# A change to a kernel

A Trainium2 kernel in Tile for eight cores. Each change is traced through the code before it is run; then its result is given, and at the end why.

## The inputs

From the reference program:

~~~python
D_MODEL = 1024
BATCH = 1
SEQ = 256
DEPTH = 2
N_META = 16
CHUNK = 64
Q_BLOCK = 128
FRONT_PAD = Q_BLOCK - N_META
EPS = 1e-6
NEG = -1e30
ROPE_THETA = 10000.0
GROUP_W = D_MODEL // 4
GLA_HEADS = 4
GLA_DK = GROUP_W // GLA_HEADS // 2
GLA_DV = GROUP_W // GLA_HEADS
GLA_GATE_RANK = 16
GLA_TAU = 16.0
RET_HEADS = 4
RET_DK = GROUP_W // RET_HEADS
RET_DV = GROUP_W // RET_HEADS
MLA_HEADS = 4
MLA_Q_RANK = 192
MLA_KV_RANK = 64
MLA_NOPE = 64
MLA_ROPE = 32
MLA_DV = GROUP_W // MLA_HEADS
DIFF_HEADS = 4
DIFF_DK = 32
DIFF_DV = GROUP_W // DIFF_HEADS
D_FF = 2816
N_EXPERTS = 8
TOP_K = 2
D_FF_EXPERT = 3584
N_DENSE = (DEPTH + 1) // 2
N_MOE = DEPTH // 2
D_IN = sum(SPLIT_SIZES)
kernel_name = "hybrid_parallel_heads_gla_ret_mla_diff_moe"
~~~

## The kernel

This version passes the check below. Parts that the changes do not touch are left out, as marked.

~~~python
import math
import numpy as np
import ml_dtypes
from concourse import mybir, bass
F32, F16, BF = mybir.dt.float32, mybir.dt.float16, mybir.dt.bfloat16
ACT = mybir.ActivationFunctionType
ALU = mybir.AluOpType
AX = mybir.AxisListType
GROUPS = [list(range(8))]
ALL = ("core_a", "core_b", "hbm")
T, NX, NM = 272, 256, 16
CAP = 96
OFF = dict(gq=0, gk=128, gv=256, lr=512, gog=528, rq=784, rk=1040, rv=1296, rog=1552,
           cq=1808, ckv=2000, kpe=2064, dq=2096, dk=2352, dv=2608)
KB1, QB4, QB5, KB3, KB4, QB1, QB2, QB3, VB, NW = 0, 128, 256, 320, 448, 560, 688, 816, 944, 1136
# ... lines 16 to 75 left out
def kernel(tc, ins, outs):
# ... lines 77 to 90 left out
    with es:
# ... lines 92 to 96 left out
        WP = mx_es.enter_context(tc.tile_pool(name="wp", bufs=1))
        TP = mx_es.enter_context(tc.tile_pool(name="tp", bufs=1))
        def ps(shape, dt=F32, tag=None):
            if tag is None:
                tag, turn[0] = turn[0], 1 - turn[0]
            return PS[tag].tile(shape, dt, name="psb", tag="psb")
# ... lines 103 to 105 left out
        def warm(n, dep=None):
            w = ps([128, 512])
            if dep is not None:
# ... lines 109 to 113 left out
        zz = P.tile([128, 256], BF, name="zz")
        v.memset(zz[:], 0.0)
        xin = TP.tile([128, 2, 1024], BF, name="xin", tag="ta_")
        min_ = TP.tile([16, 1024], BF, name="min_", tag="mx")
        cb = P.tile([128, 640 + CAP], BF, name="cb")
        nrm = P.tile([32, 128], BF, name="nrm")
# ... lines 120 to 127 left out
        idb, on1k, bdg, on1 = cb[:, 0:128], cb[:, 128:256], cb[:, 256:384], cb[:, 384:512]
        idh = ch[:, 0:128]
        triu, iota = cb[:, 512:640], cb[:, 640:640 + CAP]
        rw = P.tile([128, 8, 8], BF, name="rw")
        def load_win(li, mid=None):
            w = WP.tile([128, 8, NW], BF, name="win", tag="win")
            src = ins["w_in"][li].rearrange("(k p) c -> p k c", p=128)
            eng = [sy, sy]
            n = [0]
            def ld(dst, col, width):
                eng[n[0] % 2].dma_start(out=w[:, :, dst:dst + width], in_=src[:, :, col])
                n[0] += 1
            def hd(name, width):
                return bass.ds(head * width + OFF[name], width)
            g.memset(w[:, :, QB2 + 64:QB2 + 96], 0.0)
            ld(QB4, slice(OFF["cq"], OFF["cq"] + 288), 288)
            ld(KB3 + 96, hd("gk", 32), 32)
            ld(KB1, hd("rk", 64), 64)
            ld(KB4 + 96, slice(OFF["lr"], OFF["lr"] + 16), 16)
            ld(KB1 + 64, hd("dk", 64), 64)
            if mid:
                mid()
# ... lines 150 to 161 stand in the diff
                cp(w[:, :, KB4 + 64 + a:KB4 + 64 + a + 16], w[:, :, KB3 + 64 + b:KB3 + 64 + b + 16])
            for a, b in ((0, 32), (32, 0)):
                cp(w[:, :, KB4 + a:KB4 + a + 32], w[:, :, KB1 + b:KB1 + b + 32])
        pin = tc.keep_in_program_order
        def prep_q(w, li):
            for a, b in ((0, 32), (32, 0)):
                pin(v.tensor_copy(w[:, :, QB2 + a:QB2 + a + 32], w[:, :, QB1 + b:QB1 + b + 32]))
        def prep_v(w, li):
            wv = w[:, :, VB + 64:VB + 128]
            wm = WP.tile([128, 8, 1], F32, name=f"wm{li}")
            pin(v.tensor_reduce(out=wm[:, :, 0], in_=wv, axis=AX.X, op=ALU.add))
            v.tensor_scalar(out=wm[:], in0=wm[:], scalar1=1 / 64, scalar2=None, op0=ALU.mult)
            pin(g.tensor_tensor(out=wv, in0=wv, in1=wm[:].to_broadcast([128, 8, 64]), op=ALU.subtract))
        def load_small(li, q):
            d = {"li": li}
            d["wg"] = WP.tile([128, 32], BF, name=f"wg{li}")
            d["sc"] = sc = WP.tile([128, 6], BF, name=f"sc{li}")
            d["uq"] = WP.tile([128, 2, 160], BF, name=f"uq{li}")
            d["ukv"] = WP.tile([64, 128], BF, name=f"ukv{li}")
            d["lv"] = WP.tile([128, 4, 32], BF, name=f"lv{li}")
# ... lines 182 to 207 left out
        def prep_lam(d):
            li = d["li"]
            lam_init = 0.8 - 0.6 * math.exp(-0.3 * li)
            lv = d["lv"]
            pr = TP.tile([128, 2, 32], F32, name="pr", tag="pr")
            pin(v.tensor_tensor(out=pr[:], in0=lv[:, 0:4:2, :], in1=lv[:, 1:4:2, :], op=ALU.mult))
            sm2 = TP.tile([128, 2], F32, name="sm2", tag="sm2")
            v.tensor_reduce(out=sm2[:], in_=pr[:], axis=AX.X, op=ALU.add)
            ee = TP.tile([128, 2], F32, name="ee", tag="ee")
            s.activation(ee[:], sm2[:], ACT.Exp)
            nl = WP.tile([128, 1], F32, name=f"nlam{li}")
            v.scalar_tensor_tensor(out=nl[:], in0=ee[:, 1:2], scalar=-lam_init, in1=ee[:, 0:1], op0=ALU.add, op1=ALU.subtract)
            d["nlam"] = nl
        cf = WP.tile([128, 1632], F16, name="cf")
        smk = WP.tile([128, 288], BF, name="smk")
        bq = P.tile([128, 128], F32, name="bq")
        def mid():
            sy.dma_start(out=cf[:, 800:1632], in_=d_f32[bass.ds(pid * 128, 128), 800:1632])
        def late():
# ... lines 227 to 233 stand in the diff
        epst = P.tile([128, 2], F32, name="epst")
        v.memset(epst[:, 0:1], 1e-6)
        v.memset(epst[:, 1:2], 192e-6)
        eps1, eps192 = epst[:, 0:1], epst[:, 1:2]
        def load_wout(li):
            wo = WP.tile([128, 4, 2, 128], BF, name=f"wo{li}")
            for t in range(4):
                sy.dma_start(out=wo[(t % 2) * 64:(t % 2) * 64 + 64, :, t // 2, :],
                             in_=ins["w_out"][li][t * 256:(t + 1) * 256, :].rearrange("(j p) c -> p j c", p=64))
            return wo
        wo, wo1 = load_wout(0), load_wout(1)
        fx = GU.tile([128, 8704], BF, name="fx", tag="fx")
# ... lines 246 to 255 left out
        gu = [GU.tile([128, 2, 8, 512], BF, name=f"gu{q}") for q in range(6)]
        def load_gu(q, gate=None, parts=(0, 1)):
            if q == 6 and len(gu) == 6:
                g6 = GU.tile([128, 8704], BF, name="g6", tag="fx")
                gu.append(g6[:, 0:8192].rearrange("p (a k c) -> p a k c", a=2, k=8))
            if gate is not None:
                for a in parts:
                    g.tensor_copy(gu[q][0:1, a, 0, 0:1], gate)
# ... lines 264 to 269 left out
        hg0 = TP.tile([128, 8, T], F16, name="hg", tag="hg")
        sq0 = TP.tile([128, 8, T], BF, name="sq", tag="sq")
        xo = TP.tile([128, 2, 128], BF, name="xo", tag="ta")
        mo_ = TP.tile([16, 128], BF, name="mo_", tag="tb")
# ... lines 274 to 278 left out
        gp0 = ps([128, 32], BF)
        pe.transpose(gp0[:], nrm[:], idb[0:32, 0:32])
        v.tensor_copy(gns[:].rearrange("p a k -> p (a k)"), gp0[:])
        for k in range(0, 8, 2):
            pt = ps([128, 2, T], BF)
# ... lines 284 to 292 left out
        prep_k(win)
# ... lines 294 to 297 left out
        def gained(h, gi, n, pool, perm=None):
            hg = pool.tile([128, 8, T], F16, name="hg", tag="hg")
            for k in range(8):
                o = hg[:, k, 0:n]
                if perm:
                    o = o.rearrange("p (f S t) -> p f S t", f=2, t=16)
                v.tensor_scalar(out=o, in0=perm(h[:, k, 0:n]) if perm else h[:, k, 0:n], scalar1=gns[:, gi, k:k + 1],
                                scalar2=None, op0=ALU.mult)
            return hg
        def squares(h, n, pool, perm=None):
            sq = pool.tile([128, 8, T], BF, name="sq", tag="sq")
            for c in range(4):
                if perm:
                    for k in (2 * c, 2 * c + 1):
                        o, a = sq[:, k, 0:n].rearrange("p (f S t) -> p f S t", f=2, t=16), perm(h[:, k, 0:n])
# ... lines 313 to 331 left out
        def allgather(src, shape, dt, name, tag, pool):
            every = pool.tile([128, 8] + shape, dt, name=name, tag=tag)
            pat = "R p a b -> S p R a b" if len(shape) == 2 else "R p a -> S p R a"
# ... lines 335 to 342 left out
        qs = WP.tile([128, 2, 144], BF, name="qs")
# ... lines 344 to 349 left out
        nxt = {}
# ... lines 351 to 359 left out
        def mixer(li, h, win, sp, wo, hname, htag, hpool):
            nq = 144 if li == 0 else 128
            man = contextlib.ExitStack()
            if li == 0:
                hg, sq = hg0, sq0
            else:
                sq = squares(h, T, TP)
                hg = gained(h, li, T, TP)
# ... lines 368 to 370 left out
            v.tensor_copy(hq[:, :, 0:128], hg[:, :, bass.ds(half * 128, 128)])
            if li == 0:
                v.tensor_copy(hq[:, :, 128:144], hg[:, :, 256:272])
                prep_small(sp)
            man.enter_context(tc.manual_schedule(engines={mybir.EngineType.PE, mybir.EngineType.DVE, mybir.EngineType.Activation}))
            sc = sp["sc"]
            gp = slice(96, 128)
            def t(shape, dt, name):
                return TP.tile(shape, dt, name=name, tag=name)
            def tt_(o, a, b, op=ALU.mult):
                v.tensor_tensor(out=o, in0=a, in1=b, op=op)
            def gt_(o, a, b, op=ALU.mult):
                g.tensor_tensor(out=o, in0=a, in1=b, op=op)
            def stt(o, a, sca, b):
                v.scalar_tensor_tensor(out=o, in0=a, scalar=sca, in1=b, op0=ALU.mult, op1=ALU.mult)
            def proj(p, off, m, q, ks=range(8)):
                for k in ks:
                    pe.matmul(p, win[:, k, off:off + m], hq[:, k, :] if q else hg[:, k, :], start=(k == 0), stop=(k == 7))
# ... lines 389 to 392 left out
            b3, ms = ps([128, T], tag=0), None
            b4, b1 = ps([128, T], tag=1), ps([128, T], tag=1)
            b78, vq9 = ps([128, 2, 256], tag=1), ps([128, 2, 256], tag=1)
            b7, b8, vq, b9 = b78[:, 0, :], b78[:, 1, :], vq9[:, 0, :], vq9[:, 1, :]
# ... lines 397 to 400 left out
            rs, rt, rq_ = t([128, T], F32, "rs"), t([128, 3], F32, "rt"), t([128, nq], F32, "rq_")
            lr, b3s = t([128, T], F16, "lr"), t([128, T], F32, "b3s")
            SKr, CKr = t([96, T], F32, "SKr"), t([64, T], F32, "CKr")
            CQr, SQr = t([64, nq], F32, "CQr"), t([64, nq], F32, "SQr")
            cs, crs = t([64, T], BF, "cs"), t([64, T], F32, "crs")
            b5s, b6s = t([128, nq], F32, "b5s"), t([64, nq], F32, "b6s")
            gm_, ga = t([128, T], F32, "gm_"), t([128, T], F32, "ga")
            tk1, tk2 = t([96, T], F32, "tk1"), t([96, T], F32, "tk2")
            km, qm = t([96, T], F16, "km"), t([96, nq], F16, "qm")
            ta, tb = t([96, nq], F32, "ta"), t([96, nq], F32, "tb")
# ... lines 411 to 420 stand in the diff
                rstd_from(ms[:, 0:T], rs[:], eps1)
                gt_(SKr[:], SK[0:96, :], rs[0:96, :])
                gt_(CKr[:], CK[0:64, :], rs[0:64, :])
            def p_b56():
                proj(b56[:, 0, 0:nq], QB4, 128, True)
                proj(b56[0:64, 1, 0:nq], QB5, 64, True)
# ... lines 427 to 440 stand in the diff
            def p_b3s():
                tt_(b3s[:], b3[:], rs[:])
                s.activation(cs[:], b3s[0:64, :], ACT.Square)
                gt_(tk1[64:96, :], b3s[64:96, :], CK[64:96, :])
                v.tensor_copy(rq_[:, 0:128], rs[:, bass.ds(half * 128, 128)])
                if li == 0:
                    v.tensor_copy(rq_[:, 128:144], rs[:, 256:272])
                gt_(CQr[:], CQ[0:64, 0:nq], rq_[0:64, :])
                gt_(SQr[:], SQ[0:64, 0:nq], rq_[0:64, :])
            def p_rt():
                for x_ in range(3):
                    mm = 128 if x_ < 2 else 16
                    pe.matmul(ms[0:mm, 272 + x_:273 + x_], rs[:, x_ * 128:x_ * 128 + mm], colk[:], start=True, stop=True)
                s.copy(rt[:, 0:2], ms[:, 272:274])
                s.copy(rt[0:16, 2:3], ms[0:16, 274:275])
            def p_cms():
                D["cms"] = cms = ps([128, T], tag=0)
                pe.matmul(cms[0:64, :], bdg[0:64, 0:64], cs[:], start=True, stop=True)
# ... lines 459 to 464 stand in the diff
                s.activation(ga[gp, :], z[gp, :], ACT.Abs, bias=sc[gp, 0:1])
            def p_ga2():
                s.activation(ga[gp, :], ga[gp, :], ACT.Exp, scale=-1.0)
                s.activation(ga[gp, :], ga[gp, :], ACT.Ln, bias=1.0)
            def p_gm():
                v.tensor_scalar(out=gm_[gp, :], in0=z[gp, :], scalar1=sc[gp, 0:1], scalar2=0.0, op0=ALU.add, op1=ALU.min)
            def p_qms():
                D["qms"] = qms = ps([128, T], tag=0)
                for i in range(2):
                    pe.matmul(qms[:, 0:nq], on1, qs[:, i, 0:nq], start=(i == 0), stop=(i == 1))
            def p_crs():
                rstd_from(D["cms"][0:64, :], crs[:], eps1[0:64])
            def p_qrs():
                D["qrs"] = qrs = t([128, nq], F32, "qrs")
                rstd_from(D["qms"][:, 0:nq], qrs[:], eps192)
            def p_scan():
                cm, cq = t([128, 273], F32, "cm"), t([128, 129], F32, "cq")
                v.tensor_tensor_scan(out=cm[gp, 257:273], data0=gm_[gp, 256:272], data1=ga[gp, 256:272], initial=0.0,
                                     op0=ALU.add, op1=ALU.subtract)
                v.tensor_copy(cm[gp, 0:1], cm[gp, 272:273])
                v.tensor_tensor_scan(out=cm[gp, 1:257], data0=gm_[gp, 0:256], data1=ga[gp, 0:256], initial=cm[gp, 272:273],
                                     op0=ALU.add, op1=ALU.subtract)
                v.tensor_copy(cq[gp, :], cm[gp, bass.ds(half * 128, 129)])
                rp, rn = t([128, 2], F32, "rp"), t([128, 2], F32, "rn")
                v.tensor_scalar(out=rp[gp, :], in0=cq[gp, 0:128:64], scalar1=1 / 16, scalar2=None, op0=ALU.mult)
                v.tensor_scalar(out=rn[gp, :], in0=cq[gp, 0:128:64], scalar1=-1 / 16, scalar2=None, op0=ALU.mult)
                D.update(cm=cm, cq=cq, rp=rp, rn=rn)
            def p_mx():
                D["mx"] = mx = t([128, 2, T], F32, "mx")
                for c in range(2):
                    v.tensor_scalar(out=mx[gp, c, :], in0=D["cm"][gp, 1:273], scalar1=D["cq"][gp, 64 * c + 64:64 * c + 65],
                                    scalar2=None, op0=ALU.max)
            def p_dec():
                cm, cq, mx, rp, rn = (D[x_] for x_ in ("cm", "cq", "mx", "rp", "rn"))
                D["kt"] = kt_ = t([128, 2, T], F32, "kt_")
                for c in range(2):
                    s.activation(mx[gp, c, :], mx[gp, c, :], ACT.Exp, scale=-1 / 16, bias=rp[gp, c:c + 1])
                    gt_(kt_[gp, c, :], b3s[gp, :], mx[gp, c, :])
                eq = t([128, nq], F32, "eq")
                for c in range(2):
                    s.activation(eq[gp, 64 * c:64 * c + 64], cq[gp, 1 + 64 * c:65 + 64 * c], ACT.Exp, scale=1 / 16, bias=rn[gp, c:c + 1])
                if li == 0:
                    s.activation(eq[gp, 128:144], cm[gp, 257:273], ACT.Exp, scale=1 / 16)
                    D["ekm"] = ekm = t([128, 16], F32, "ekm")
# ... lines 509 to 518 stand in the diff
            def p_qn():
                for i, b in enumerate((b5s, b6s)):
                    r = slice(0, 128 - 64 * i)
                    stt(qn[r, i, 0:nq], b[r, :], sc[r, 4 + i:5 + i], D["qrs"][r, :])
            def p_kn():
                D["kn"] = kn = ps([128, T], tag=1)
                pe.matmul(kn[0:64, :], sp["ukv"][:, 0:64], D["ckn"][:], start=True, stop=True)
                s.copy(km[0:64, :], kn[0:64, :])
                gt_(km[64:96, :], tk1[64:96, :], tk2[64:96, :], ALU.add)
            def p_vm():
                ckn = D["ckn"]
                vmp = ps([128, 3, 64], tag=0)
                for tt in range(2):
                    pe.matmul(vmp[:, tt, :], ckn[:, tt * 128:tt * 128 + 128], sp["ukv"][:, 64:128], start=True, stop=True)
                pe.matmul(vmp[0:16, 2, :], ckn[:, 256:272], sp["ukv"][:, 64:128], start=True, stop=True)
# ... lines 534 to 546 stand in the diff
            def p_kd():
                stt(kd[64:128, :], b1[64:128, :], 32 ** -0.5, rs[64:128, :])
            def p_qz():
                for m in range(2):
                    r = slice(64 + 32 * m, 96 + 32 * m)
                    tt_(qz[r, 1 + m, 0:nq], b7[r, 0:nq], rq_[r, :])
            def p_tk2():
                tt_(tk2[:], b4[0:96, :], SKr[:])
            def p_tk1():
                tt_(tk1[0:64, :], b1[0:64, :], CKr[:])
                gt_(rk[0:64, :], tk1[0:64, :], tk2[0:64, :], ALU.add)
            def p_rq():
                tt_(ta[0:64, :], b7[0:64, 0:nq], CQr[:])
                tt_(tb[0:64, :], b8[0:64, 0:nq], SQr[:])
# ... lines 561 to 567 stand in the diff
                else:
                    pe.matmul(sS[0:nr, 0:ncol], qz[:, m, qsl], kd[:, ksl], start=False, stop=True)
            def s_max(m, si):
                nr, ncol = segs[si][0:2]
                D["nm", m, si] = nm = t([128, 1], F32, f"nm{si}{m}")
                v.tensor_reduce(out=nm[0:nr], in_=D["S", m, si][0:nr, 0:ncol], axis=AX.X, op=ALU.max, negate=True)
            def s_exp(m, si):
                nr, ncol = segs[si][0:2]
                pr, sm = t([128, ncol], F16, f"pr{si}{m}"), t([128, 1], F32, f"sm{si}{m}")
                s.activation(pr[0:nr, :], D["S", m, si][0:nr, 0:ncol], ACT.Exp, bias=D["nm", m, si][0:nr], accum_out=sm[0:nr])
                D["p", m, si] = pr, sm
            def s_scale(m, si):
                nr = segs[si][0]
                pr, sm = D["p", m, si]
                v.reciprocal(out=sm[0:nr], in_=sm[0:nr])
                dg = t([128, 128], F16, f"dg{si}{m}")
                if m == 2:
                    v.tensor_scalar(out=dg[0:nr, 0:nr], in0=idh[0:nr, 0:nr], scalar1=sm[0:nr], scalar2=sp["nlam"][0:nr],
# ... lines 586 to 588 left out
                D["w", m, si] = pr, dg
            def d_(f, ms_=(1, 2)):
                for si in S2:
                    for m in ms_:
                        f(m, si)
            def weights(ms_):
                o = 0 if ms_[0] == 0 else 1
                wT = t([128, 2, 128], F16, f"wT{o}")
                for si in S2:
                    prs = [D["w", m, si] for m in ms_]
                    if si == 0:
# ... lines 600 to 612 left out
            def av(o_, m, va, c):
                r, wT = slice(64 * m, 64 * m + 64), D["wT", m]
                pe.matmul(o_[r, 0:nq], va[:, 2, c], wTm[:, m, 0:nq], start=True, stop=False)
                for tt in range(2):
                    pe.matmul(o_[r, 0:128], va[:, tt, c], wT[:, tt, :], start=False, stop=(tt == 1))
            def p_vs():
                for x_ in range(3):
                    p_ = D["vp"][:, x_, :] if x_ < 2 else vq[0:16, :]
                    n_ = 128 if x_ < 2 else 16
                    s.mul(vs[0:n_, x_, :], p_[:, 0:192], rt[0:n_, x_:x_ + 1])
            def decayed(kind):
                D["sT", kind] = sT = ps([128, 400], tag=0)
                if kind == 0:
                    kt_, qt = D["kt"], D["qt"]
                    for c in range(2):
                        for tt in range(2):
                            pe.matmul(sT[:, tt * 128 + c * 64:tt * 128 + c * 64 + 64], kt_[gp, c, tt * 128:tt * 128 + 128],
                                      qt[gp, c * 64:c * 64 + 64], start=True, stop=True, tile_position=(96, 0))
                        pe.matmul(sT[0:16, 256 + c * 64:320 + c * 64], kt_[gp, c, 256:272], qt[gp, c * 64:c * 64 + 64],
                                  start=True, stop=True, tile_position=(96, 0))
                    if li == 0:
                        pe.matmul(sT[0:16, 384:400], D["ekm"][gp, :], qt[gp, 128:144], start=True, stop=True, tile_position=(96, 0))
                else:
                    for tt in range(2):
                        pe.matmul(sT[:, tt * 128:tt * 128 + 128], rk[:, tt * 128:tt * 128 + 128], rq[:, 0:128], start=True, stop=True)
                    pe.matmul(sT[0:16, 256:256 + nq], rk[:, 256:272], rq[:, 0:nq], start=True, stop=True)
            def decay(kind):
                M, sT, pt = (GM, DT)[kind], D["sT", kind], ptk[kind]
                tt_(pt[:, 0:256], sT[:, 0:256], M[:, 0:256])
                tt_(pt[0:16, 256:256 + nq], sT[0:16, 256:256 + nq], M[0:16, 256:256 + nq])
            gg = t([128, nq], F32, "gg")
            def p_og():
                D["og"] = og = t([128, nq], F32, "og")
                tt_(og[:], b9[:, 0:nq], rq_[:])
                g.tensor_scalar(out=gg[:], in0=og[:], scalar1=-80.0, scalar2=None, op0=ALU.max)
            def p_gg():
                s.activation(gg[:], gg[:], ACT.Exp, scale=-1.0)
                s.activation(gg[:], gg[:], ACT.Ln, bias=1.0)
                s.activation(gg[:], gg[:], ACT.Exp, scale=-1.0)
            def p_gg2():
# ... lines 653 to 659 stand in the diff
                    pt = ptk[kind]
                    r = slice(64 * kind, 64 * kind + 64)
                    pe.matmul(o1[r, 0:nq], vs[:, 2, r], pt[:, 256:256 + nq], start=True, stop=False)
                    for tt in range(2):
                        pe.matmul(o1[r, 0:128], vs[:, tt, r], pt[:, tt * 128:tt * 128 + 128], start=False, stop=(tt == 1))
                s.activation(osq[:], o1[:, 0:nq], ACT.Square)
                tt_(gg[:], gg[:], o1[:, 0:nq])
            def p_oms():
                D["oms"] = oms = ps([128, T], tag=1)
                pe.matmul(oms[:, 0:nq], bdg, osq[:], start=True, stop=True)
            def p_ors():
                ors = t([128, nq], F32, "ga")
                rstd_from(D["oms"][:, 0:nq], ors[:], eps1)
                tt_(osend[:, 0, :], gg[:], ors[:])
            def p_o2():
                D["o2"] = o2 = ps([128, T], tag=1)
                av(o2, 1, vs, slice(128, 192))
                s.activation(dsq[rd, :], o2[rd, 0:nq], ACT.Square)
            def p_dms():
                D["dms"] = dms = ps([128, T], tag=1)
                pe.matmul(dms[rd, 0:nq], bdg[rd, rd], dsq[rd, :], start=True, stop=True)
            def p_drs():
                drs = t([128, nq], F32, "qt")
                rstd_from(D["dms"][rd, 0:nq], drs[rd, :], eps1[rd])
                stt(osend[rd, 1, :], D["o2"][rd, 0:nq], sc[rd, 2:3], drs[rd, :])
            def p_o3():
# ... lines 686 to 807 stand in the diff
            warm(3, osend[:, 0, 0:128])
            oall = allgather(osend[:], [2, nq], F16, f"oall{li}", "ta_", TP)
            dl = ps([128, T])
            for i in range(8):
                jj, t2 = i // 2, i % 2
                pe.matmul(dl[:, 0:256], wo[:, jj, t2, :], oall[:, 2 * jj:2 * jj + 2, t2, 0:128], start=(i == 0), stop=(i == 7))
            parts = [(dl[:, 0:256], slice(0, 256))]
            if li == 0:
# ... lines 816 to 823 left out
        def ffn0(h):
# ... lines 825 to 827 left out
            hg = gained(h, 2, T, TP)
# ... lines 829 to 832 left out
            for k in range(8):
                for b in range(3):
                    m = 128 if b < 2 else 96
                    for p_, w_ in zip(pgu[b], (fg, fu)):
                        pe.matmul(p_[0:m, :], w_[:, k, b * 128:b * 128 + m], hg[:, k, :], start=(k == 0), stop=(k == 7))
# ... lines 838 to 864 left out
            with tc.collective(replica_groups=GROUPS, shared_outs=[fr[:]], sems=1) as cc:
                (recv,) = cc.sems
                inc = cc.remote_dma_broadcast_einops(fr[:], fs[:], remote_sem=recv, rearrange="R p S f -> S p R f")
                cc.wait_inc(recv, inc, acquire=[fr[:]])
            pr = ps([128, T])
            for r in range(8):
                pe.matmul(pr[:], idh, fr[:, r, :], start=(r == 0), stop=(r == 7))
            h = publish([(pr[:], slice(0, T))], T, "h2", "h0", TP)
# ... lines 873 to 878 stand in the diff
        prep_q(nxt["win"], 1)
        prep_v(nxt["win"], 1)
        prep_small(nxt["sp"])
        prep_lam(nxt["sp"])
        h2 = ffn0(h1)
        load_gu(1, h2[0:1, 0, 0:1], (1,))
        h3 = mixer(1, h2, nxt["win"], nxt["sp"], wo1, "h3", "h3", P)
        load_gu(5, h3[0:1, 0, 0:1])
# ... lines 887 to 889 left out
        M = es.enter_context(tc.tile_pool(name="m", bufs=1, reuse_waits="tile"))
        wd = []
        for q in range(7):
            w_ = DP.tile([128, 4, 1024], BF, name=f"wd{q}")
            sy.dma_start(out=w_[:], in_=wds[:, q * 4:q * 4 + 4, :])
            wd.append(w_)
        hg = gained(h3, 3, NX, M, lambda a: a.rearrange("p (S f t) -> p f S t", f=2, t=16))
        sq = squares(h3, NX, M, lambda a: a.rearrange("p (S f t) -> p f S t", f=2, t=16))
        lg, tp, mst = ps([128, 2, 8]), [ps([128, 1024], F16) for _ in range(2)], ps([128, 2])
        tok = lambda a, tt: a[:, tt * 128:tt * 128 + 128]
        for tt in range(2):
            for k in range(8):
                pe.matmul(lg[:, tt, :], tok(hg[:, k, 0:NX], tt), rw[:, k, :], start=(k == 0), stop=(k == 7))
        for tt in range(2):
            for k in range(8):
                pe.transpose(tp[tt][:, k * 128:k * 128 + 128], tok(hg[:, k, 0:NX], tt), idh)
        for tt in range(2):
            for k in range(8):
                pe.matmul(mst[:, tt:tt + 1], tok(sq[:, k, 0:NX], tt), on1k[:, 0:1], start=(k == 0), stop=(k == 7))
# ... lines 909 to 912 left out
        for tt in range(2):
            v.tensor_scalar(out=lgs[:, tt, :], in0=lg[:, tt, :], scalar1=rt[:, tt:tt + 1], scalar2=None, op0=ALU.mult)
        for tt in range(2):
            s.mul(hnT[:, tt, :], tp[tt][:], rt[:, tt:tt + 1])
        m8 = M.tile([128, 2, 8], F32, name="m8")
        for tt in range(2):
            v.max(m8[:, tt, :], lgs[:, tt, :])
# ... lines 920 to 923 left out
        mkb = M.tile([128, 2], BF, name="mkb")
# ... lines 925 to 947 left out
        fnb = M.tile([128, 256], BF, name="fnb")
# ... lines 949 to 951 left out
        def expert_pass(n):
# ... lines 953 to 955 left out
            for tt in range(2):
                v.tensor_scalar(out=oh[:, tt, :], in0=iota, scalar1=pz[:, tt:tt + 1], scalar2=mk[:, tt, :],
                                op0=ALU.is_equal, op1=ALU.mult)
            xg = M.tile([128, 8, CAP], F16, name="xg", tag="xg")
            for a in range(2):
                gp_ = ps([128, 4, CAP])
                for k in range(4):
                    c = (a * 4 + k) * 128
                    for tt in range(2):
                        pe.matmul(gp_[:, k, :], hnT[:, tt, c:c + 128], oh[:, tt, :], start=(tt == 0), stop=(tt == 1))
# ... lines 966 to 970 left out
            for tt in range(2):
                pe.transpose(op_[:, tt, :], oh[:, tt, :], idh)
            oT = M.tile([CAP, 2, 128], F16, name="oT", tag="oT")
            v.tensor_copy(oT[:], op_[:])
            hid = M.tile([128, 28, CAP], BF, name="hid", tag="hidm")
# ... lines 976 to 994 left out
            for c in range(2):
                for tt in range(2):
                    cp_ = ps([128, 512])
                    pe.matmul(cp_[:], oT[:, tt, :], ys[:, c, :], start=True, stop=True)
                    m_ = mo[:, tt, c * 512:c * 512 + 512]
                    if n:
                        v.scalar_tensor_tensor(out=m_, in0=cp_[:], scalar=gt[:, tt, :], in1=m_, op0=ALU.mult, op1=ALU.add)
                    elif tt:
                        v.tensor_scalar(out=m_, in0=cp_[:], scalar1=gt[:, tt, :], scalar2=None, op0=ALU.mult)
                    else:
                        s.mul(m_, cp_[:], gt[:, tt, :])
# ... lines 1006 to 1010 left out
        mr = M.tile([128, 2, 1024], F16, name="mr", tag="hg")
        with tc.collective(replica_groups=GROUPS, shared_outs=[mr[:]], sems=1) as cc:
            (recv,) = cc.sems
            inc = cc.remote_dma_broadcast_einops(mr[:], mo[:], remote_sem=recv, rearrange="R (S t) f n -> S (R t) f n")
# ... lines 1015 to 1025 left out
        fsq = M.tile([128, 256], BF, name="fsq", tag="hidm")
# ... lines 1027 to 1032 left out
        fo = M.tile([128, 256], BF, name="fo")
        v.scalar_tensor_tensor(out=fo[:], in0=fin[:], scalar=frs[:], in1=fnb[:], op0=ALU.mult, op1=ALU.mult)
        fa = M.tile([128, 8, 256], BF, name="fa", tag="sq")
        with tc.collective(replica_groups=GROUPS, shared_outs=[fa[:]], sems=1) as cc:
            (recv,) = cc.sems
            inc = cc.remote_dma_broadcast_einops(fa[:], fo[:], remote_sem=recv, repeat="R p n -> S p R n")
# ... lines 1039 to 1042 left out
~~~

## The check

Each version is built for the chip and then run in the instruction-level simulator with its race detector on. The run must end, and the outputs must be finite and agree with the reference within bounds. A version can fail by a data race, a semaphore race, a deadlock, NaN or inf, wrong values, a read of memory that it has not written, or a refusal by the build. The simulator fills memory that was never written with NaN and refuses most reads of bytes that still belong to an earlier tile. Tile gives a tile its slot at its first write; tiles of one tag take their slots in the order in which the code first writes them, while other ready work may be reordered; a deadlock over slots is found when the kernel is built.

## Change 1, to the kernel above

~~~diff
--- before.py
+++ after.py
@@ -150,12 +150,16 @@
             ld(QB1, hd("rq", 64), 64)
             ld(QB1 + 64, hd("dq", 64), 64)
             ld(QB2 + 96, hd("gq", 32), 32)
-            ld(VB + 64, hd("rv", 64), 64)
-            ld(VB, hd("gv", 64), 64)
-            ld(VB + 128, hd("dv", 64), 64)
-            ld(QB3, hd("gog", 64), 64)
-            ld(QB3 + 64, hd("rog", 64), 64)
-            return w
+            def more(gate=None):
+                if gate is not None:
+                    for c in (VB, QB3, VB + 64, VB + 128, QB3 + 64):
+                        g.tensor_copy(w[0:1, 0, c:c + 1], gate)
+                ld(VB + 64, hd("rv", 64), 64)
+                ld(VB, hd("gv", 64), 64)
+                ld(VB + 128, hd("dv", 64), 64)
+                ld(QB3, hd("gog", 64), 64)
+                ld(QB3 + 64, hd("rog", 64), 64)
+            return w, more
         def prep_k(w):
             cp = v.tensor_copy
             for a, b in ((0, 16), (16, 0)):
@@ -227,7 +231,8 @@
             sy.dma_start(out=cf[:, 0:800], in_=d_f32[bass.ds(pid * 128, 128), 0:800])
             sy.dma_start(out=smk[:], in_=d_sm[bass.ds(pid * 128, 128), :])
         sp = load_small(0, g)
-        win = load_win(0, mid)
+        win, more = load_win(0, mid)
+        more()
         late()
         DT, GM = cf[:, 0:400], cf[:, 400:800]
         CK, SK, CQ, SQ = cf[:, 800:1072], cf[:, 1072:1344], cf[:, 1344:1488], cf[:, 1488:1632]
@@ -411,10 +416,6 @@
             rk, rq = kd, qz[:, 0, :]
             msc = 96 ** -0.5
             D = {}
-            def p_k():
-                for k in range(8):
-                    for b, off, m in ((b3, KB3, 128), (b4, KB4, 112), (b1, KB1, 128)):
-                        proj(b[0:m, :], off, m, False, (k,))
             def p_ms():
                 for k in range(8):
                     pe.matmul(ms[:, 0:T], on1k, sq[:, k, 0:T], start=(k == 0), stop=(k == 7))
@@ -427,14 +428,15 @@
             def p_b78():
                 proj(b78[:, 0, 0:nq], QB1, 128, True)
                 proj(b78[:, 1, 0:nq], QB2, 128, True)
-            def p_v():
-                D["vp"] = vp = ps([128, 2, 256], tag=0)
+            def p_vq():
                 for k in range(8):
                     pe.matmul(vq[0:16, 0:192], hg[:, k, 256:272], win[:, k, VB:VB + 192], start=(k == 0), stop=(k == 7))
-                for tt in range(2):
-                    for k in range(8):
-                        pe.matmul(vp[:, tt, 0:192], hg[:, k, tt * 128:tt * 128 + 128], win[:, k, VB:VB + 192],
-                                  start=(k == 0), stop=(k == 7))
+            def p_vp(tt):
+                if tt == 0:
+                    D["vp"] = ps([128, 2, 256], tag=1)
+                for k in range(8):
+                    pe.matmul(D["vp"][:, tt, 0:192], hg[:, k, tt * 128:tt * 128 + 128], win[:, k, VB:VB + 192],
+                              start=(k == 0), stop=(k == 7))
             def p_lr():
                 tt_(lr[96:112, :], b4[96:112, :], rs[96:112, :])
                 pe.matmul(z[gp, :], sp["wg"][96:112, :], lr[96:112, :], start=True, stop=True, tile_position=(96, 96))
@@ -459,6 +461,7 @@
             def p_b56s():
                 tt_(b5s[:], b5[:, 0:nq], rq_[:])
                 tt_(b6s[:], b6[0:64, 0:nq], rq_[0:64, :])
+            def p_qs():
                 s.activation(qs[:, 0, 0:nq], b5s[:], ACT.Square)
                 s.activation(qs[0:64, 1, 0:nq], b6s[:], ACT.Square)
             def p_ga():
@@ -509,10 +512,10 @@
                     s.activation(ekm[gp, :], cm[gp, 257:273], ACT.Exp, scale=-1 / 16)
                     gt_(ekm[gp, :], ekm[gp, :], b3s[gp, 256:272])
                 D["qt"] = qt = t([128, nq], F32, "qt")
-                stt(qt[gp, :], D["qg"][gp, :], 32 ** -0.5, eq[gp, :])
+                gt_(qt[gp, :], D["qg"][gp, :], eq[gp, :])
             def p_qg():
-                D["qg"] = qg = t([128, nq], F32, "og")
-                tt_(qg[gp, :], b8[gp, 0:nq], rq_[gp, :])
+                D["qg"] = qg = t([128, nq], F32, "qg")
+                stt(qg[gp, :], b8[gp, 0:nq], 32 ** -0.5, rq_[gp, :])
             def p_ckn():
                 D["ckn"] = ckn = t([64, T], F16, "ckn")
                 stt(ckn[:], b3s[0:64, :], sc[0:64, 3:4], crs[:])
@@ -534,13 +537,16 @@
                 s.copy(vm[:, 0:2, :], vmp[:, 0:2, :])
                 s.copy(vm[0:16, 2, :], vmp[0:16, 2, :])
             def p_qab():
-                qab = ps([128, 2, 256], tag=1)
+                qab = ps([128, 2, 256], tag=0)
                 qa, qb = qab[:, 0, :], qab[:, 1, :]
                 for i in range(2):
                     pe.matmul(qa[0:96, 0:nq], sp["uq"][:, i, 0:96], qn[:, i, 0:nq], start=(i == 0), stop=(i == 1))
                 for i in range(2):
                     pe.matmul(qb[0:96, 0:nq], sp["uq"][:, i, 64:160], qn[:, i, 0:nq], start=(i == 0), stop=(i == 1))
                 s.mul(qm[0:64, :], qa[0:64, 0:nq], msc)
+                D["qab"] = qa, qb
+            def p_qm():
+                qa, qb = D["qab"]
                 stt(ta[64:96, :], qa[64:96, 0:nq], msc, CQ[64:96, 0:nq])
                 stt(tb[64:96, :], qb[64:96, 0:nq], msc, SQ[64:96, 0:nq])
                 gt_(qm[64:96, :], ta[64:96, :], tb[64:96, :], ALU.add)
@@ -561,7 +567,13 @@
                 gt_(rq[0:64, 0:nq], ta[0:64, :], tb[0:64, :], ALU.add)
             def s_mm(m, si):
                 nr, ncol, qsl, ksl, msk = segs[si]
-                D["S", m, si] = sS = ps([128, T], tag=0)
+                if si and m:
+                    if m == 1:
+                        D["Sx"] = ps([128, 2, 16], tag=0)
+                    sS = D["Sx"][:, m - 1, :]
+                else:
+                    sS = ps([128, T], tag=0)
+                D["S", m, si] = sS
                 pe.matmul(sS[0:nr, 0:ncol], idb[:, 0:nr], msk, start=True, stop=False)
                 if m == 0:
                     pe.matmul(sS[0:nr, 0:ncol], qm[:, qsl], km[:, ksl], start=False, stop=True)
@@ -653,7 +665,7 @@
                 stt(gg[:], D["og"][:], sc[:, 1:2], gg[:])
             osend = t([128, 2, nq], F16, f"osend{li}")
             rd = slice(64, 128)
-            osq, dsq = t([128, nq], BF, "osq"), t([128, nq], BF, "dsq")
+            osq, dsq = t([128, nq], BF, "cs"), t([128, nq], BF, "dsq")
             def p_o1():
                 o1 = ps([128, T], tag=1)
                 for kind in range(2):
@@ -686,122 +698,88 @@
                 o3 = ps([128, T], tag=1)
                 av(o3, 0, vm, slice(0, 64))
                 s.copy(osend[0:64, 1, :], o3[0:64, 0:nq])
+            proj(b3[:], KB3, 128, False)
+            p_ms()
+            proj(b4[0:112, :], KB4, 112, False)
+            p_b56()
+            p_lr()
+            p_b3s()
+            p_cms()
+            p_ga()
+            p_b56s()
+            proj(b1[:], KB1, 128, False)
+            p_ga2()
+            p_qs()
+            p_gm()
+            p_rt()
+            p_qms()
+            p_tk2()
             if li == 0:
-                proj(b3[:], KB3, 128, False)
-                p_ms()
-                proj(b4[0:112, :], KB4, 112, False)
-                p_b56()
-                p_lr()
-                p_b3s()
-                p_rt()
-                p_cms()
-                p_b56s()
-                p_ga()
-                p_ga2()
-                p_gm()
-                p_qms()
-                proj(b1[:], KB1, 128, False)
-                p_crs()
-                p_qrs()
-                p_scan()
-                prep_q(win, li)
-                p_b78()
-                prep_lam(sp)
                 ho_ = ps([128, T], BF, tag=0)
                 for tt in range(2):
                     pe.transpose(ho_[:, tt * 128:tt * 128 + 128], xo[:, tt, :], idb)
                 pe.transpose(ho_[:, 256:272], mo_[:], idb[0:16, 0:16])
+                prep_q(win, li)
+            p_b78()
+            p_crs()
+            p_qrs()
+            p_scan()
+            if li == 0:
+                prep_v(win, li)
+            p_mx()
+            p_qg()
+            p_dec()
+            if li:
+                proj(b9[:, 0:nq], QB3, 128, True)
+                p_vq()
+            p_kd()
+            p_qz()
+            d_(s_mm)
+            if li:
+                p_vp(0)
+            p_ckn()
+            p_tk1()
+            p_kn()
+            p_qn()
+            p_qab()
+            d_(s_max)
+            p_qm()
+            d_(s_exp)
+            decayed(0)
+            if li == 0:
+                prep_lam(sp)
                 s.copy(hO[:], ho_[:])
-                p_mx()
-                p_ckn()
-                p_kd()
-                p_tk2()
-                p_kn()
-                p_qz()
-                d_(s_mm)
-                p_qg()
-                p_dec()
-                p_qn()
-                d_(s_max)
-                d_(s_exp)
-                p_qab()
-                p_tk1()
-                prep_v(win, li)
-                p_vm()
-                d_(s_mm, (0,))
-                d_(s_scale)
-                p_v()
-                p_rq()
-                d_(s_max, (0,))
-                d_(s_exp, (0,))
-                decayed(0)
-                p_vs()
+                p_vq()
+                p_vp(0)
+            p_vp(1)
+            if li == 0:
                 proj(b9[:, 0:nq], QB3, 128, True)
-                nxt["win"] = load_win(1)
+                nxt["win"], nxt["more"] = load_win(1)
                 nxt["sp"] = load_small(1, sy)
                 sy.dma_start(out=rw[:], in_=ins["moe_router"][0].rearrange("(k p) e -> p k e", p=128))
                 sy.dma_start(out=bq[:], in_=d_id[:, :])
-                decay(0)
-                decayed(1)
-                weights((1, 2))
-                p_og()
-                d_(s_scale, (0,))
-            else:
-                p_k()
-                p_ms()
-                p_b56()
-                p_b78()
-                p_lr()
-                p_b3s()
-                p_rt()
-                proj(b9[:, 0:nq], QB3, 128, True)
-                p_cms()
-                p_ga()
-                p_b56s()
-                p_kd()
-                p_ga2()
-                p_qz()
-                d_(s_mm)
-                p_qms()
-                p_gm()
-                d_(s_max)
-                d_(s_exp)
-                p_crs()
-                p_qrs()
-                p_scan()
-                p_v()
-                d_(s_scale)
-                p_mx()
-                p_qg()
-                p_ckn()
-                p_tk2()
-                p_kn()
-                p_qn()
-                p_qab()
-                p_tk1()
-                p_dec()
-                weights((1, 2))
-                p_vm()
-                p_vs()
-                d_(s_mm, (0,))
-                p_og()
-                p_rq()
-                d_(s_max, (0,))
-                d_(s_exp, (0,))
-                decayed(0)
-                decayed(1)
-                d_(s_scale, (0,))
-                decay(0)
+            d_(s_scale)
+            d_(s_mm, (0,))
+            decay(0)
+            p_vs()
+            d_(s_max, (0,))
+            d_(s_exp, (0,))
+            p_og()
+            p_rq()
+            weights((1, 2))
+            decayed(1)
+            p_vm()
             p_gg()
             decay(1)
+            d_(s_scale, (0,))
             p_gg2()
+            p_o1()
+            p_oms()
             p_o2()
-            p_o1()
             weights((0,))
             p_dms()
-            p_oms()
+            p_ors()
             p_drs()
-            p_ors()
             p_o3()
             man.close()
             man.enter_context(tc.manual_schedule(engines={mybir.EngineType.PE}))
@@ -873,6 +851,7 @@
             man.close()
             return h
         h1 = mixer(0, None, win, sp, wo, "h1", "h0", TP)
+        nxt["more"](h1[0:1, 0, 0:1])
         load_gu(0, h1[0:1, 0, 0:1])
         load_gu(1, h1[0:1, 0, 0:1], (0,))
         prep_k(nxt["win"])
~~~

### Trace

1. The diff, in order.
 - `load_win` returns `w, more`. `more(gate)` writes five one-element gates into `w`, then issues the five VB/QB3 loads.
 - The top level calls `more()` at once for layer 0.
 - `p_k` is deleted.
 - `p_v` splits into `p_vq` (vq, in vq9) and `p_vp(tt)`. `vp` moves from PSUM tag 0 to tag 1.
 - `p_b56s` loses its two squares to `p_qs`.
 - `qt` becomes a GpSimd multiply. `qg` gets its own tag, with the scale 32 ** -0.5 moved into it.
 - `qab` moves from tag 1 to tag 0, and `p_qm` is split off.
 - `s_mm` puts the si≠0, m=1,2 scores into one tile `Sx` [128,2,16] on tag 0.
 - `osq` takes the tag "cs".
 - The two schedules merge into one. For li=0, `ho_` is written before `p_b78`, and `s.copy(hO[:], ho_[:])` comes after `d_(s_exp)`.
 - After mixer 0, `nxt["more"](h1[0:1, 0, 0:1])` is called.

2. Gates. `g.tensor_copy(w[0:1, 0, c:c + 1], gate)` writes columns VB, QB3, VB+64, VB+128 and QB3+64. Each of the five loads that follow overwrites its own gate column: VB+64, VB, VB+128, QB3, QB3+64. Each load therefore has a write-after-write on a gate that reads h1, and Tile makes that wait. Source and destination are SBUF, so GpSimd is legal. The zeroed range QB2+64 to QB2+96 is not touched. For layer 1, `prep_v(nxt["win"], 1)` reads VB+64 and is written after the call to `more`. Closed.

3. Scaling. Before: qg = b8·rq_, qt = qg·32^-0.5·eq. After: qg = b8·32^-0.5·rq_, qt = qg·eq. The product is the same. `gt_` reads `qg` and `eq`, both SBUF tiles from `t`; the PSUM operand `b8` stays with DVE. `p_qg()` precedes `p_dec()`, so `D["qg"]` exists. Closed.

4. `osq` on "cs". `cs` is [64,272] BF, 544 bytes per partition; `osq` is [128,nq], at most 288 bytes. `cs` is last read by the `p_cms` matmul. The first write of `osq` is the Square in `p_o1`, much later on ACT. Closed.

5. `Sx` accumulation. For m=1 the mask matmul has `start=True` and the score matmul `stop=True`. Then m=2 starts in the same bank and clears its bits. By the Trainium skill's PSUM page, a starting matmul clears bits and not data, and m=1 is already complete. The columns are disjoint (16 and 16). Closed.

6. How many slots can tag 0 have? The pool lines are left out, so a bound is derived from the passing code. Each `psb` tile is padded to a bank, and PSUM has 8 banks per partition.
 Old li=1, tag 1: `p_k` writes b4 and b1, `p_b78` writes b78 (2·256·4 = 2048 bytes, one bank), and `proj(b9[:, 0:nq], ...)` writes vq9.
 At that b9 projection, b4 is still owed `p_tk2`, b1 `p_kd` and `p_tk1`, and b78 `p_rq`. All these last reads are DVE work after `d_(s_max)`, or after `p_kd`, and `s_max` needs `s_mm`, which PE issues after b9.
 With three slots the old code would lock there. So tag 1 has at least 4 slots, and with `PS[0]` and `PS[1]` as separate pools, tag 0 has at most 4.

7. Tag 0 in the new li=0 order. The manual schedule covers PE, DVE and Activation, so each runs in written order.
 - b3 and `b56`/`z`/`ms` (their declarations are left out) are read by `p_b3s`, `p_b56s`, `p_gm` and `p_rt`, all before `ho_`.
 - cms and qms are read by `p_crs` and `p_qrs`, before the scores.
 - `ho_` is written with tag 0. Its reader is `s.copy(hO[:], ho_[:])`, after `d_(s_exp)`.
 - `d_(s_mm)` goes (0,1), (0,2), (1,1), (1,2): new tiles S10, S20 and Sx, with (1,2) reusing Sx.
 Live now: ho_, S10, S20, Sx, four tiles.

8. Does layer 0 run si=1? `S2` is left out. However, `weights` tests `if si == 0` inside `for si in S2`, and nq is 144 for li=0 with 16 meta queries, so the second segment belongs to layer 0. The new branch `if si and m` serves it.

9. The next tag 0 tile is `qab = ps([128, 2, 256], tag=0)`, first written by PE in `p_qab`. It is the fifth, so it must wait for a release among the four.
 - S10, S20 and Sx are last read by `s_exp`: `s.activation(pr[0:nr, :], D["S", m, si]...)`, on ACT.
 - ho_ is last read by the hO copy, on ACT.
 ACT order: `s.copy(km[0:64, :], kn[0:64, :])`, then `s.mul(qm[0:64, :], qa[0:64, 0:nq], msc)`, then the four `s_exp`, then the hO copy.
 The `s.mul` waits for the qab matmuls, which wait for a slot that only ACT instructions behind that `s.mul` can free. This is a cycle.

10. Could one of the four be free earlier? `s_max` is on DVE and needs only the scores, but the slot also needs `s_exp`, which reads the same tile. Moving `s_exp` ahead of `s.mul` is barred, since Activation is under the manual schedule. The old order had neither side of this: `s.copy(hO[:], ho_[:])` came before `p_mx`, and qab was on tag 1, written after `d_(s_exp)`. The cycle stands unless tag 0 has a fifth bank, which step 6 excludes for separate pools.

11. Tag 1 with `vp`. For li=0, b4 ends at `p_tk2`, b1 at `p_tk1` and kn at its copy, leaving b78, vq9 and vp: at most four. For li=1, vq9 is written while b1 and b78 live, vp takes b4's slot, and kn takes b1's after `p_tk1`, which is ahead of it on DVE and waits for nothing later on PE. Closed.

12. For li=1 there is no `ho_` and, by nq=128, no Sx. S10, S20 and qab are three. The trouble is confined to layer 0.

13. Weighing. Gates, scale, tag reuse, the shared score bank and tag 1 all close. The tag 0 count in layer 0 does not: ho_, S10, S20 and Sx hold four slots while qab is needed before any can be released. It depends on no timing, because the order of PE and ACT is fixed, and the build looks for slot deadlocks. The remaining doubt is the unprinted pool sizes and `S2`. The forecast is a deadlock found at build.

Verdict before the run: it deadlocks (chance of passing: 14 in 100).

### Result

The version deadlocked.

~~~text
concourse.bass_interp.DeadlockException: Deadlock detected!
Tile win_583 (needed by I-584, InstMemset from kernel.py::142) is waiting for a slot of tag 'win' (without tag= or offset=, a tile's tag is its name) of pool 'wp' (bufs=1); all of that tag's slots are held by win_157.
Tile psb_504 (needed by I-505, InstMatmult from kernel.py::543) is waiting for a slot of tag 'psb' (without tag= or offset=, a tile's tag is its name) of pool 'ps0' (bufs=4); all of that tag's slots are held by psb_420, psb_483, psb_486, psb_489.
If the tiles on a line above must be live at the same time, raise bufs= for their tag or give some of them another tag.
Core 0, ins I-506, InstMatmult from kernel.py::543 deadlocked waiting for instruction I-505, InstMatmult from kernel.py::543 to start in instruction I-506
Core 0, ins I-507, InstMatmult from kernel.py::545 deadlocked waiting for instruction I-506, InstMatmult from kernel.py::543 to start in instruction I-507
Core 0, ins I-508, InstMatmult from kernel.py::545 deadlocked waiting for instruction I-507, InstMatmult from kernel.py::545 to start in instruction I-508
Core 0, ins I-508, InstMatmult from kernel.py::545 deadlocked waiting for instruction I-506, InstMatmult from kernel.py::543 to start in instruction I-508
Core 0, ins I-509, InstActivation from kernel.py::546 deadlocked waiting for instruction I-508, InstMatmult from kernel.py::545 to complete in instruction I-509
Core 0, ins I-509, InstActivation from kernel.py::546 deadlocked waiting for instruction I-506, InstMatmult from kernel.py::543 to complete in instruction I-509
Core 0, ins I-518, InstTensorScalarPtr from kernel.py::390 deadlocked waiting for instruction I-508, InstMatmult from kernel.py::545 to complete in instruction I-518
Core 0, ins I-518, InstTensorScalarPtr from kernel.py::390 deadlocked waiting for instruction I-509, InstActivation from kernel.py::546 to complete in instruction I-518
[cut]
~~~

## Trying a fix

Step 9 found it. `psb_504` is `qab`, refused by pool 'ps0' (bufs=4); the holders `psb_420`, `psb_483`, `psb_486` and `psb_489` fit `ho_` and the three score tiles. The `win_583` line only follows from the stalled PE reads. The `hO` copy must precede `s.mul` on ACT.

~~~diff
--- before.py
+++ after.py
@@ -726,4 +726,5 @@
             p_scan()
             if li == 0:
+                s.copy(hO[:], ho_[:])
                 prep_v(win, li)
             p_mx()
@@ -749,5 +750,4 @@
             if li == 0:
                 prep_lam(sp)
-                s.copy(hO[:], ho_[:])
                 p_vq()
                 p_vp(0)
~~~

The copy needs only the `ho_` transposes, which PE issues earlier, so `qab` gets that slot as the fourth live tile. `decayed(0)` then waits for `s_exp`, which no longer has a blocked `s.mul` in front. Two later score tiles fit beside `sT`. Layer 1 has no `ho_`. Risks are the left-out PSUM tag in `weights`, SBUF space for the new "qg" tag, and a race or reuse fault that the deadlock hid. Chance of passing: 80 in 100.

The patched version passed the check.

The passing run confirms that four slots are enough for `ps0` once `ho_` ends before the scores, and that neither the "qg" tag nor `weights` brought a second fault; it was not run on a chip. The patch cures the fault. The text before the run was too strict in two places. The early `hO` copy is one cure and not the only one, since the cycle needs all four holders to be stuck behind `s.mul`. And `s_exp` is not the only release that can serve `decayed(0)`, because the last reads of `qab` are in `p_qab` and `p_qm`, which stand ahead of `d_(s_exp)`. The patch gives up only the late place of the `hO` copy, which again stands ahead of `p_mx` and of the exponentials of `p_dec` on Activation. `qab` stays on tag 0.

## Why change 1 failed

The rule that decides the case comes from the code and the slot lines: `manual_schedule` holds PE, DVE and Activation to written order, so a reader behind a blocked instruction of its own engine cannot free a slot. Before the change, `hO` was copied before `p_mx`, and `qab` used tag 1 after `d_(s_exp)`.

On a chip. The build stops while the instructions are being ordered, so no program exists and nothing reaches a chip.

On a chip. The build stops while the instructions are being ordered, so no program exists and nothing reaches a chip.

The trace in hindsight. The forecast was right. Steps 6, 7 and 9 decided it, and they hold.

Step 6 inferred "at most 4" because the pool lines are left out; the message prints `bufs=4` for `ps0`. Step 8 rested on the left-out `S2`, and the count of holders fits a second segment in layer 0. Step 12 relied on the left-out `S2` for layer 1, and the patched version ran that order clean. The trace did not mention the wait for tag 'win'. The patch touches no line of that load, and the wait is gone in the patched version, so it was a consequence and not a second fault.

To carry over. When a PSUM tile moves to another tag under `manual_schedule`, count that tag's live tiles at its first write. Then check that some holder's last reader stands, on its own engine, ahead of any instruction that waits, directly or through another engine, for the new tile or for work queued behind its first write.
